# A change to a kernel

A Trainium2 kernel in raw Bass. Each change is traced through the code before it is run; then its result is given, and at the end why.

## The inputs

From the reference program:

~~~python
D_MODEL = 2048
BATCH = 1
SEQ = 256
DEPTH = 1
POOL_WINDOWS = (2, 4, 8, 16)
POOL_GROUPS = 4
POOL_WIDTH = D_MODEL // 2
POOL_GROUP_DIM = POOL_WIDTH // POOL_GROUPS
GLA_HEADS = 4
GLA_KEY_DIM = D_MODEL // 2
GLA_VALUE_DIM = D_MODEL
GLA_HEAD_K = GLA_KEY_DIM // GLA_HEADS
GLA_HEAD_V = GLA_VALUE_DIM // GLA_HEADS
GLA_GATE_RANK = 16
GLA_GATE_TAU = 16.0
GLA_CHUNK = 64
D_FF = -(-8 * D_MODEL // (3 * 256)) * 256
N_BRANCHES = 2
EPS = 1e-6
IN_SIZES = (POOL_WIDTH, GLA_KEY_DIM, GLA_KEY_DIM, GLA_VALUE_DIM, GLA_GATE_RANK, GLA_VALUE_DIM, N_BRANCHES * D_MODEL)
D_IN = sum(IN_SIZES)
DEPTH_2 = 2
MEM_TOKENS = 256
ROPE_THETA = 10000.0
Q_BLOCK = 128
MLA_HEADS = D_MODEL // 256
QK_NOPE_DIM = 128
QK_ROPE_DIM = 64
QK_HEAD_DIM = QK_NOPE_DIM + QK_ROPE_DIM
V_HEAD_DIM = 128
Q_LORA_RANK = D_MODEL // 4
KV_LORA_RANK = D_MODEL // 8
MLA_WIDTH = MLA_HEADS * V_HEAD_DIM
CONV_WIDTH = D_MODEL // 4
CONV_K = 3
MEM_HEADS = 4
MEM_HEAD_DIM = D_MODEL // 16
def setup_inputs(seed=0):
    out = dict(first_inputs(seed))
    for name, value in second_inputs(seed + 1).items():
        if name != "x":
            out[name + "_2"] = value
    return out
def setup_inputs(seed=0):
    import zlib
    import numpy as np
    out = dict(_drawn_inputs(seed))
    spreads = {}
    factors = {'b_branch_gates': 8.0,
     'q_norm_g_2': 8.0,
     'kv_norm_g_2': 8.0,
     'mem_norm_g_2': 8.0,
     'post_norm_g_2': 3.627}
    for name, (base, spread) in spreads.items():
        noise = np.random.default_rng([zlib.crc32(name.encode()), seed]).standard_normal(out[name].shape)
        drawn = base * np.exp(spread * noise) if base else spread * noise
        out[name] = __import__('jax').numpy.asarray(drawn.astype(out[name].dtype))
    for name, factor in factors.items():
        out[name] = (out[name] * factor).astype(out[name].dtype)
    return out
~~~

## The kernel

This version passes the check below. Parts that the changes do not touch are left out, as marked.

~~~python
from contextlib import ExitStack
import numpy as np
import concourse.bass as bass
from concourse import mybir
F32 = mybir.dt.float32
F32R = mybir.dt.float32r
I32 = mybir.dt.int32
ACT = mybir.ActivationFunctionType
ALU = mybir.AluOpType
AX = mybir.AxisListType
T = 256
DM = 2048
EPS = 1e-6
NRAW, NSPLIT, AHEAD = 6, 4, 3
LAST, NLAST = "o13", 8
# ... lines 16 to 20 left out
TWO_PI = 6.283185307179586
# ... lines 22 to 35 left out
PARTS = ((0, 3), (3, 3), (6, 3), (9, 2))
# ... lines 37 to 67 left out
def weight_groups(a):
    k16 = range(16)
    out = []
    def add(name, act, w, c0, n=512, kts=k16, **more):
        out.append(Group(name, act, [(w[:, c0:c0 + n], n)], kts, **more))
# ... lines 73 to 81 left out
    for c in range(4):
# ... lines 83 to 85 left out
        add(f"yb{c}", "oT", a["w_branch_b"][0], 512 * c, ev=("d", 1))
    for c in range(4):
        add(f"wo{c}", "mixT", a["w_out"][0], 512 * c, ev=("a" if c == 3 else "d", 2))
    add("mk0", "memT", a["w_mk_2"][0], 0, gain="mem0", ev=("a", 2))
    add("mv0", "memT", a["w_mv_2"][0], 0, gain="mem0", ev=("a", 2))
    def gate_up(part):
        c0, n = PARTS[part]
        for c in range(c0, c0 + n):
            add(f"fg{c}", "x2T", a["w_ffn_gate"][0], 512 * c, ev=("a", 2))
            add(f"fu{c}", "x2T", a["w_ffn_up"][0], 512 * c)
    def down(part):
        c0, n = PARTS[part]
        rows = a["w_ffn_down"][0][c0 * 512:(c0 + n) * 512, :]
        for c in range(4):
            add(f"d{part}{c}", f"fT{part % 2}", rows, 512 * c, kts=range(4 * n), ev=("a", 1) if part == 0 else ("d", 2))
# ... lines 101 to 140 left out
class Plan:
    def __init__(self, groups):
        self.groups = groups
        self.g = {g.name: g for g in groups}
        self.first, self.end, self.evac, self.slabs, self.slab_at = {}, {}, {}, [], []
        self.split, self.loaded = [], []
        n, ev, ops, landed = 0, {"a": 0, "d": 0}, 0, [0] * NRAW
        for g in groups:
# ... lines 149 to 163 left out
            self.evac[g.name] = ev[g.ev[0]]
# ... lines 165 to 190 left out
ADDS, TURNS = (4, 6, 8, 11), 9
MEM_FROM, MEM_LOADS, MEM_SPLITS = ("d30", "o00"), ((-16, -15, 6, 10), (4, 5, 14, 20)), ((1, 5, 12, 16), (8, 12, 20, 26))
ROUNDS = ((56, 60, 63, 69), (70, 74, 77, 81), (96, 100, 103, 107), (118, 122, 125, 129), (140, 144, 147, 151),
          (158, 162, 165, 169))
# ... lines 195 to 201 stand in the diff
class Waits:
    def __init__(self, engine):
        self.engine, self.seen = engine, {}
    def wait_ge(self, sem, value):
        if self.seen.get(id(sem), 0) < value:
            self.seen[id(sem)] = value
            self.engine.wait_ge(sem, value)
class Memory:
    pass
def buffers(nc, ctx):
    m = Memory()
    base = 1152
    def at(name, shape, off, dt=F32):
        return nc.alloc_sbuf_tensor_at(name, shape, dt, offset=base + int(off * 1024))
# ... lines 216 to 219 left out
    m.pb = {i: ctx.enter_context(nc.psum_tensor(f"pb{i}", [128, 512], F32)) for i in (4, 5, 6, 7)}
# ... lines 221 to 262 left out
    m.mixT = halves("mixT", 16, RB, RB + 16)
# ... lines 264 to 274 left out
    m.memA = [halves("memA0", 8, RA, RA + 16), halves("memA1", 8, RA + 8, 208)]
    m.memB = [halves("memB0", 8, RC + 44, RC + 60), halves("memB1", 8, RC + 52, RC + 68)]
    m.memS = [[at(f"memS{n}{i}", [128, 4, T], o) for i, o in enumerate((first, 4.5))] for n, first in ((0, 196), (1, 208))]
    m.facc = at("facc", [128, 2, DM], RC + 16)
    m.FST = [at(f"fst{i}", [128, 2, 512], RC + 32 + 4 * i) for i in range(2)]
# ... lines 280 to 285 stand in the diff
    m.qT = [halves(f"qT{i}", 2, RC + 16 + 4 * i, RC + 18 + 4 * i) for i in range(2)]
    m.qTr = [halves(f"qTr{i}", 1, RC + 24 + 2 * i, RC + 25 + 2 * i) for i in range(2)]
    m.kT = [halves(f"kT{i}", 2, RC + 28 + 4 * i, RC + 30 + 4 * i) for i in range(2)]
    m.qmT = halves("qmT", 4, RC + 28, RC + 32)
    m.mkS = halves("mkS", 4, RC + 36, RC + 40)
# ... lines 291 to 307 left out
    m.acts = {"hT": m.hT, "paT": m.paT, "mixT": m.mixT, "memT": m.memT, "x2T": m.x2T, "fT0": m.fT[0], "fT1": m.fT[1],
# ... lines 309 to 343 left out
    return next(i for i, (_, end) in enumerate(PIECES) if k < end)
def ready(p, act, k, layer):
# ... lines 346 to 350 left out
    if act == "mixT":
        return "mix_l", k // 2 + 1
    if act in ("memT", "memA", "memB"):
        return "mem_l", k // 4 + 1 if act == "memT" else {"memA": 4, "memB": 20}[act] + k + 1
# ... lines 355 to 360 left out
def sync_program(nc, s, m, a, cst, cpool, gains, out, p):
# ... lines 362 to 377 left out
    def spread(dst, src):
        e.dma_start(dst[:, :], src.broadcast_to([128, DM])).then_inc(s["d_bc"], 16)
    def memory_again(n):
        for c in range(4):
            yield p.first[MEM_FROM[n]] + MEM_LOADS[n][c]
            if n:
                w.wait_ge(s["mm"], p.end["mv1"])
# ... lines 385 to 390 stand in the diff
        e.dma_start(m.poolM[:, :, :, :].rearrange("p a g t -> p (a g t)"), cpool).then_inc(s["d_pm"], 16)
        yield 13
        e.dma_start(m.wpool[:, :, :], a["w_pool"][0].rearrange("g (c p) d -> p (g c) d", p=128)).then_inc(s["d_wp"], 16)
        yield 30
# ... lines 395 to 401 left out
        for n in range(8):
# ... lines 403 to 406 left out
            else:
                yield p.end[f"g{'ab'[br]}{c - 1}"] + 2
                w.wait_ge(s["ev_d"], p.evac[f"g{'ab'[br]}{c - 1}"])
# ... lines 410 to 414 left out
        w.wait_ge(s["av_m"], 8)
        for h in range(2):
            e.dma_start(m.posi[:, h:h + 1], a["positions_2"][0:1, h * 128:(h + 1) * 128].rearrange("a p -> p a")
                        ).then_inc(s["d_pos"], 16)
        e.dma_start(m.invf[:, :], cst[:, C_INV:C_INV + 32]).then_inc(s["d_pos"], 16)
# ... lines 420 to 426 stand in the diff
            e.dma_start(m.X[:, :, part(c)], x_in[:, :, part(c)]).then_inc(s["d_x"], 16)
        yield p.end["d20"] + 1
        w.wait_ge(s["mm"], p.end["mv0"])
        spread(m.BC2, a["norm_ffn_post"])
# ... lines 431 to 455 left out
    for half in range(2):
        for c in range(4):
            w.wait_ge(s["xr"], 24 + 4 * half + c + 1)
            e.dma_start(o[:, half, part(c)], m.X[:, half, part(c)]).then_inc(s["d_out"], 16)
def gpsimd_program(nc, s, m, p):
# ... lines 461 to 469 left out
    def last_part(dst, bc, loads):
        w.wait_ge(s["d_bc"], loads)
        for half in range(2):
            e.tensor_tensor(dst[:, half, part(3)], dst[:, half, part(3)], bc[:, part(3)], ALU.mult).then_inc(s["scl"], 1)
# ... lines 474 to 481 left out
    w.wait_ge(s["ev_a"], p.evac["wo3"])
# ... lines 483 to 487 left out
    for l in range(2):
# ... lines 489 to 491 left out
        if l == 0:
            inverse_root("lay0")
            w.wait_ge(s["ev_a"], p.evac["o03"])
# ... lines 495 to 499 left out
def tensor_program(nc, s, m, p):
# ... lines 501 to 503 left out
    bank = {}
    def free(b):
        if b in bank:
            w.wait_ge(s[bank[b][0]], bank[b][1])
    def turn(b, j, src):
        w.wait_ge(s["d_id"], 16)
        for half in range(2):
            o = j * T + half * 128
            ins = e.transpose(pb[b][:, o:o + 128], src[half], ident[:, :])
        return ins
    def turn_pair(b, src, f0):
        for j in range(2):
            ins = turn(b, j, [src[:, half, (f0 + j) * 128:(f0 + j + 1) * 128] for half in range(2)])
        return ins
    def row_sums(at0, src, sem, value, done, stat):
        yield at0
        free(5)
        w.wait_ge(s["nh"], 2)
        w.wait_ge(s[sem], value)
        for half in range(2):
            ins = e.matmul(pb[5][:, half:half + 1], src[:, half * 128:half * 128 + 128], m.ones, start=True, stop=True)
        ins.then_inc(s[done], 1)
        bank[5] = ("st_v", RS[stat])
    def pool(c):
        for i in range(2):
            ft0 = 4 * c + 2 * i
            yield POOL[c] + i
            free(4 + i)
            w.wait_ge(s["ev_a"], p.evac[f"p{c}"])
            w.wait_ge(s["d_pm"], 16)
            for f in range(2):
# ... lines 535 to 537 left out
                ins = e.matmul(pb[4 + i][:, o + 128:o + T], late, win[:, 1, 128:T], start=False, stop=True,
                               skip_group_check=True)
            ins.then_inc(s["pool_m"], 1)
        for i in range(2):
# ... lines 542 to 545 left out
            for f in range(2):
                o, cols = pb[4 + i][:, f * T:(f + 1) * T], slice(f * 128, (f + 1) * 128)
                for h in range(2):
# ... lines 549 to 551 left out
                    ins = e.matmul(o, wh[:, cols], dl, start=False, stop=(h == 1))
            ins.then_inc(s["pool_m"], 1)
            bank[4 + i] = ("paT_l", 2 * j + 2)
    def decay():
        for i in range(4):
# ... lines 557 to 559 left out
            free(b)
            w.wait_ge(s["ev_d"], p.evac["g"])
# ... lines 562 to 564 left out
            bank[b] = ("la_d", 3 * i + 1)
    def qk_turns(h):
        for i in range(2):
            yield (p.end[f"qk{h}"] + 8 if h else QK0) + 2 * i
            free(6 + i)
            w.wait_ge(s["ev_a"], p.evac[f"qk{h}"])
            for j in range(2):
                cols = slice((2 * i + j) * 128, (2 * i + j + 1) * 128)
                blocks = [m.ring[h % 2][:, half, cols] for half in range(2)]
                ins = turn(6 + i, j, blocks[::-1] if i else blocks)
            ins.then_inc(s["qk_t"], 1)
            bank[6 + i] = ("qk_c", 2 * h + i + 1)
    def head(h):
        V, E = m.HV[h], m.E
        at0 = p.end[f"v{h}"]
        yield at0 + 2
        free(4)
        w.wait_ge(s["la_d"], 16)
        w.wait_ge(s["d_cm"], 32)
        for half in range(2):
            for ft in range(2):
                c0, o = h * 256 + ft * 128, half * 256 + ft * 128
                ins = e.matmul(pb[4][:, o:o + 128], m.la[:, half, c0:c0 + 128], m.cM[:, half * 128:half * 128 + 128],
                               start=True, stop=True)
        ins.then_inc(s["sc_m"], 1)
        bank[4] = ("g_c", 2 * h + 1)
        for i in range(2):
            yield at0 + 22 + i
            free(4 + i)
            w.wait_ge(s["e_m"], 16 * h + 16)
            for j in range(4):
                for ft in range(2):
                    ins = e.matmul(pb[4 + i][:, j * 128:j * 128 + 128], E[:, 4 * i + j, 0, ft, :], E[:, 4 * i + j, 1, ft, :],
                                   start=(ft == 0), stop=(ft == 1))
            ins.then_inc(s["lev_m"], 1)
            bank[4 + i] = ("at_d", 9 * h + 1 + 2 * i)
        yield at0 + 31
        w.wait_ge(s["at_d"], 9 * h + 9)
        w.wait_ge(s["ev_d"], p.evac[f"v{h}"])
        for half, of in ((0, ((0, 0),)), (1, ((2, 0), (1, 1)))):
            for i, (block, rows) in enumerate(of):
                for n, (x, y) in enumerate(((0, 0), (0, 1), (1, 0))):
                    ins = e.matmul(pb[4 + half][:, :], m.ATS[x][:, block, :], V[y][:, rows, :], start=(i == 0 and n == 0),
                                   stop=(block < 2 and n == 2))
            ins.then_inc(s["av_m"], 1)
        bank[4], bank[5] = ("on_d", 2 * h + 1), ("on_d", 2 * h + 2)
        for i in range(2):
            yield at0 + 36 + i
            free(6 + i)
# ... lines 614 to 620 stand in the diff
            w.wait_ge(s["mix_d"], c + 1)
            turn_pair(6 + i, m.ring[2 * (c % 2)], 2 * i).then_inc(s["mix_t"], 1)
            bank[6 + i] = ("mix_l", 2 * c + i + 1)
    def mk_turns(l):
        for i in range(2):
            yield p.end[f"mk{l}"] + (2, 9)[l] + 2 * i
            free(6 + i)
            w.wait_ge(s["ev_a"], p.evac[f"mk{l}"])
            turn_pair(6 + i, m.MST[l], 2 * i).then_inc(s["mk_t"], 1)
            bank[6 + i] = ("mk_c", 2 * l + i + 1)
    def residual_turns(r, ats):
        for i in range(8):
            yield ats[i]
            b, c = 6 + i % 2, i // 2
            free(b)
# ... lines 636 to 648 stand in the diff
            yield at0 + i
            free(6 + i)
            w.wait_ge(s["ev_a"], p.evac[f"{name}{l}"])
            if name == "kv":
                w.wait_ge(s["kv_s"], 2 * l + 2)
            turn_pair(6 + i, S, 2 * i).then_inc(s[f"{name}_t"], 1)
            bank[6 + i] = (f"{name}_l", (l * n + i + 1) * 2)
    def attention(l, r, which):
        idx = 2 * (6 * l + r)
        if which == 0:
            j = r % 2
            for ln in range(2):
                free(4 + ln)
            if r < 2:
                w.wait_ge(s["qm_l"], 2 * l + r + 1)
                w.wait_ge(s["mk_l"], l + 1)
                w.wait_ge(s["ev_a"], p.evac[f"mv{l}"])
                for ln in range(2):
                    h = 2 * r + ln
                    for qh in range(2):
# ... lines 669 to 671 left out
                        ins = e.matmul(o, m.qmT[1][:, h, qs], m.mkS[0][:, h, :], start=False, stop=True)
                    ins.then_inc(s["sc"], 1)
            else:
# ... lines 675 to 677 left out
                w.wait_ge(s["ev_d"], p.evac[f"ukv{l}{r - 2}"])
                (qh_, ql_), (kh_, kl_) = m.qT[j], m.kT[j]
                for ln in range(2):
                    for qh in range(2):
# ... lines 682 to 686 left out
                        ins = e.matmul(o, m.qTr[j][ln][:, 0, qs], m.kpeT[1][:, 0, :], start=False, stop=True)
                    ins.then_inc(s["sc"], 1)
        if which == 1:
            for ln in range(2):
                free(6 + ln)
                w.wait_ge(s["ex"], 2 * (idx + ln) + 2)
                for kk in range(2):
                    ins = turn(6 + ln, kk, [m.P[ln][:, qh, kk * 128:kk * 128 + 128] for qh in range(2)])
                ins.then_inc(s["pt_t"], 1)
                bank[6 + ln] = ("pt_c", idx + ln + 1)
        if which == 2:
            for ln in range(2):
                h = 2 * r + ln if r < 2 else 2 * (r - 2) + ln
                w.wait_ge(s["pt_c"], idx + ln + 1)
                for qh in range(2):
                    for kk in range(2):
                        v = m.mv[l][:, kk, h * 128:h * 128 + 128] if r < 2 else m.vt[:, kk, h, :]
                        ins = e.matmul(pb[4 + ln][:, qh * 128:qh * 128 + 128], m.PT[ln][:, kk, qh * 128:qh * 128 + 128], v,
                                       start=(kk == 0), stop=(kk == 1))
                ins.then_inc(s["pv"], 1)
                bank[4 + ln] = ("ys", 2 * (idx + ln) + 2)
        if which == 3:
            for ln in range(2):
                free(6 + ln)
                w.wait_ge(s["ys"], 2 * (idx + ln) + 2)
                turn(6 + ln, 0, [m.P[ln][:, qh, 0:128] for qh in range(2)]).then_inc(s["yt_t"], 1)
                bank[6 + ln] = ("y_l", idx + ln + 1)
    def uq_turn(l, j):
        S = m.S2[S2_OF[f"uq{j}"]]
        free(6)
        w.wait_ge(s["ev_a"], p.evac[f"uq{l}{j}"])
        for f in range(2):
            ins = turn(6, f, [S[:, half, f * 192:f * 192 + 128] for half in range(2)])
        ins.then_inc(s["uq_t"], 1)
        bank[6] = ("uq_l", 4 * l + j + 1)
    def uqr_turn(l, j):
        free(7)
        w.wait_ge(s["rp"], RP[f"uq{l}{j}"])
        turn(7, 0, [m.rope_o[:, half, :] for half in range(2)]).then_inc(s["uqr_t"], 1)
        bank[7] = ("uqr_l", 2 * (4 * l + j + 1))
    def layer(l):
# ... lines 728 to 731 left out
        free(7)
        w.wait_ge(s["rp"], RP[f"kv{l}"])
        turn(7, 0, [m.kpd[:, half, :] for half in range(2)]).then_inc(s["kp_t"], 1)
        bank[7] = ("kp_l", l + 1)
        for i in range(2):
            yield L + 50 + 2 * i
            free(6 + i)
            w.wait_ge(s["ev_a"], p.evac[f"qm{l}"])
            turn_pair(6 + i, m.S2[S2_OF["qm"]], 2 * i).then_inc(s["qm_t"], 1)
            bank[6 + i] = ("qm_l", 2 * l + i + 1)
# ... lines 742 to 765 left out
        for i in range(2):
            yield L + 171 + 2 * i
            free(6 + i)
            w.wait_ge(s["ev_d"], p.evac[f"xi{l}"])
            turn_pair(6 + i, m.S2[0], 2 * i).then_inc(s["u_t"], 1)
            bank[6 + i] = ("u_c", 2 * l + i + 1)
        for i in range(2):
            yield L + 186 + i
            free(6 + i)
            w.wait_ge(s["ev_d"], p.evac[f"gb{l}_"])
            turn_pair(6 + i, m.gates[2], 2 * i).then_inc(s["gb_t"], 1)
            bank[6 + i] = ("gbm", 2 * l + i + 1)
    def background():
        yield from row_sums(20, m.xsum, "xrd", 5, "xss", "x")
        yield from pool(0)
        yield from pool(1)
        yield from decay()
# ... lines 783 to 795 stand in the diff
                yield from mk_turns(1)
            yield from layer(l)
    w.wait_ge(s["warm"], 1)
    for _ in range(9):
        e.matmul(pb[4][:, :], m.warm[:, 0:128], m.warm[:, :], start=True, stop=True)
# ... lines 801 to 803 left out
    for i, g in enumerate(p.groups):
# ... lines 805 to 808 left out
        for k in g.kts:
# ... lines 810 to 813 left out
            if k == g.kts[0] and i >= 2:
                before = p.groups[i - 2]
                w.wait_ge(s[f"ev_{before.ev[0]}"], p.evac[before.name])
# ... lines 817 to 821 left out
            elif g.act in ("fT0", "fT1"):
                w.wait_ge(s["f_l"], 2 * PARTS[int(g.name[1])][0] + k // 2 + 1)
            else:
                sem, value = ready(p, g.act, k, layer_of)
                w.wait_ge(s[sem], value)
# ... lines 827 to 831 left out
            at0 = (n - p.slabs[j][2]) * g.n
            c = slice(at0, at0 + g.n)
            first, last = k == g.kts[0], k == g.kts[-1]
            if g.swap:
                o = acc[0:96, 0, 0:T]
                hs, ls = (x[:, 6 * at0:6 * at0 + 96] for x in (h, l))
                e.matmul(o, hs, ah[:, kk, :], start=first, stop=False)
                e.matmul(o, ls, ah[:, kk, :], start=False, stop=False)
                ins = e.matmul(o, hs, al[:, kk, :], start=False, stop=last)
            elif n == 0:
                for x, y, sem in ((ah, h, "hi"), (al, h, "hT_l"), (ah, l, "lo")):
                    w.wait_ge(s[sem], 1)
                    for half in range(2):
                        ins = e.matmul(acc[:, half, :], x[:, 0, half * 128:half * 128 + 128], y[:, c], start=(sem == "hi"),
                                       stop=False)
            elif g.name.startswith("ukv"):
                for b in range(2):
                    o, c = acc[:, 0, b * T:(b + 1) * T], slice(at0 + b * 128, at0 + b * 128 + 128)
# ... lines 850 to 852 left out
                c = slice(at0 + 256, at0 + 512)
                for half in range(2):
# ... lines 855 to 857 left out
                    ins = e.matmul(o, al[:, kk, t], h[:, c], start=False, stop=last, skip_group_check=True)
            else:
                for half in range(1 if g.name == LAST else 2):
# ... lines 861 to 864 left out
                    ins = e.matmul(o, al[:, kk, t], h[:, c], start=False, stop=last)
            if g.name != LAST:
                ins.then_inc(s["mm"], 1)
            elif last:
                ins.then_inc(s["half"], 1)
# ... lines 870 to 881 left out
def scalar_program(nc, s, m, xT, lead, p):
# ... lines 883 to 890 left out
    e.activation(m.first, m.ones, ACT.Copy).then_inc(s["sq0"], 1)
    def squares(src, into):
        n = 1
        for d in src.shape[1:]:
# ... lines 895 to 898 left out
        e.activation(m.junk[:, 0:n], src, ACT.Square, accum_out=into).then_inc(s["sq"], 1)
    def view(b, n=2):
        return m.pb[b][:, 0:n * T].rearrange("p (n t) -> p n t", t=T)
    def high_gain(b, dst, k0, gname, g0, sem):
        w.wait_ge(s["d_gain"], 16)
        for j in range(2):
            e.activation(dst[:, k0 + j, :], view(b)[:, j, :], ACT.Copy, scale=m.gcol(gname, g0 + j)).then_inc(s[sem], 1)
    def taken(i, name, dst, func=ACT.Copy, scale=None, n=512):
        acc = m.pm[p.groups.index(p.g[name]) % 2]
        w.wait_ge(s["mm"], p.end[name])
        for half in range(2):
            e.activation(dst[:, half, 0:n], acc[:, half, 0:n], func, scale=m.rs[scale][:, half:half + 1]
# ... lines 911 to 916 left out
    def out_last(name, dst):
        acc = m.pm[p.groups.index(p.g[name]) % 2]
        for half in range(2):
            e.activation(dst[:, half, part(3)], acc[:, half, :], ACT.Copy).then_inc(s["ev_a"], 1)
# ... lines 921 to 941 left out
        before = {"uq0": ("kv_t", l + 1), "uq1": ("qm_t", 2 * l + 2), "uq2": ("uq_t", 4 * l + 2),
                  "uq3": ("uq_t", 4 * l + 3)}[key]
# ... lines 944 to 998 left out
    def layer(l):
# ... lines 1000 to 1107 left out
        for i in range(2):
# ... lines 1109 to 1111 left out
            e.activation(m.uT[l][:, 2 * i:2 * i + 2, :], view(6 + i), ACT.Copy).then_inc(s["u_c"], 1)
        for i in range(2):
# ... lines 1114 to 1116 left out
            e.activation(m.yT[0][:, 8 + 2 * i:10 + 2 * i, :], m.cT[l][:, 2 * i:2 * i + 2, :], ACT.Copy
# ... lines 1118 to 1134 left out
    def background():
        for k in range(16):
            yield k - 1 if k < 2 else k // 2
            w.wait_ge(s[f"d_t{piece(k)}"], 16)
            e.activation(m.hT[0][:, k, :], m.xT[:, k, :], ACT.Copy, scale=m.lead[:, k:k + 1]).then_inc(s["hT_h"], 1)
# ... lines 1140 to 1142 left out
        def pooled(c):
            for i in range(2):
# ... lines 1145 to 1147 left out
                e.activation(m.dT[0][:, ft0:ft0 + 2, :], view(4 + i), ACT.Copy).then_inc(s["dT_h"], 1)
# ... lines 1149 to 1152 left out
        for i in range(2):
# ... lines 1154 to 1156 left out
            e.activation(m.wpS[0][:, 4 * i:4 * i + 4, :], m.wpool[:, 4 * i:4 * i + 4, :], ACT.Copy).then_inc(s["wp_h"], 1)
# ... lines 1158 to 1165 left out
        e.activation(m.wguS[:, :], m.wgu[:, :], ACT.Copy).then_inc(s["gu"], 1)
        yield p.end["g"]
        w.wait_ge(s["mm"], p.end["g"])
        e.activation(m.glrT[:, :], m.pm[0][0:96, 0, 0:T], ACT.Copy).then_inc(s["g_h"], 1)
# ... lines 1170 to 1174 left out
        for h in range(4):
            yield p.end[f"qk{h}"] if h else QK0 - 4
            if h >= 2:
                w.wait_ge(s["qk_t"], 2 * h - 2)
                w.wait_ge(s["dg"], 2 * h - 2)
# ... lines 1180 to 1185 left out
            for i in range(2):
# ... lines 1187 to 1190 left out
                e.activation((m.HQ, m.HK)[i][h][:, :, :, :].rearrange("p h f t -> p f h t"),
                             view(6 + i).rearrange("p f (h t) -> p f h t", h=2), ACT.Copy).then_inc(s["qk_c"], 1)
# ... lines 1193 to 1195 left out
            for half in range(2):
                e.activation(m.HV[h][0][:, half, :], acc[:, half, :], ACT.Copy, scale=m.rs["x"][:, half:half + 1]
                             ).then_inc(s["v_h"], 1)
            yield p.end[f"v{h}"] + 3
            w.wait_ge(s["sc_m"], h + 1)
            if h:
                w.wait_ge(s["sd"], 17 * h)
            G = m.pb[4][:, :].rearrange("p (h f t) -> p h f t", h=2, f=2)
            e.activation(m.G[:, 0:2, :, :], G, ACT.Copy).then_inc(s["g_c"], 1)
            w.wait_ge(s["g_c"], 2 * h + 1)
            e.activation(m.G[:, 2, :, :], m.G[:, 0, :, :], ACT.Copy).then_inc(s["g_c"], 1)
            for n, (l, _) in enumerate(WORKED):
                yield p.end[f"v{h}"] + 7 + n
                w.wait_ge(s["sd"], 17 * h + DIFFS[l or 7])
                X = m.E[:, l, 0:2, :, :] if l != 6 else m.E[:, l, 1:2, :, :]
                e.activation(X, X, ACT.Exp).then_inc(s["sc_e"], 1)
            yield p.end[f"r{h}"]
            if h >= 2:
                w.wait_ge(s["oT_t"], 2 * h - 2)
            taken(0, f"r{h}", m.ring[2 + h % 2], ACT.Silu, "x")
            yield p.end[f"v{h}"] + 27
            w.wait_ge(s["at_d"], 9 * h + 8)
            if h:
                w.wait_ge(s["av_m"], 2 * h)
            e.activation(m.ATS[0][:, :, :], m.AT[:, :, :], ACT.Copy).then_inc(s["a_h"], 1)
            yield p.end[f"v{h}"] + 32
            for half in range(2):
                w.wait_ge(s["av_m"], 2 * h + half + 1)
                squares(m.pb[4 + half][:, :], m.ssq[f"h{h}"][:, half:half + 1])
            for i in range(2):
                yield p.end[f"v{h}"] + 37 + i
                w.wait_ge(s["oT_t"], 2 * h + i + 1)
                high_gain(6 + i, m.oT[h][0], 2 * i, "gla", 2 * i, "oT_h")
        for c in range(4):
            for br in range(2):
                yield p.end[f"g{'ab'[br]}{c}"] + 2
                G = m.ring[2 * (c % 2) + br]
# ... lines 1233 to 1242 stand in the diff
                                 ).then_inc(s["rp_a"], 1)
        for c in range(2):
            yield p.end[f"wo{c}"]
            out_squares(f"wo{c}", "wo", c)
        for c in range(4):
# ... lines 1248 to 1250 left out
            e.activation(m.memT[0][:, 4 * c:4 * c + 4, :], m.memR[c][:, :, :], ACT.Copy).then_inc(s["mem_h"], 1)
# ... lines 1252 to 1264 left out
        for i in range(2):
            yield p.end["mk0"] + 3 + 2 * i
            w.wait_ge(s["mk_t"], i + 1)
            e.activation(m.mkT[0][:, 2 * i:2 * i + 2, :], view(6 + i), ACT.Copy).then_inc(s["mk_c"], 1)
# ... lines 1269 to 1271 left out
        yield p.end["mv0"]
        taken(0, "mv0", m.mv[0], scale="mem")
        for q, (c0, n) in enumerate(PARTS):
            for c in range(c0, c0 + n):
# ... lines 1276 to 1290 stand in the diff
                    acc = m.pm[p.groups.index(p.g[f"d0{c}"]) % 2]
                    w.wait_ge(s["mm"], p.end[f"d0{c}"])
                    w.wait_ge(s["xr"], 8)
                    e.activation(m.facc[:, :, part(c)], acc[:, :, :], ACT.Copy).then_inc(s["ev_a"], 1)
        for c in range(4):
            yield from memory_high(0, c)
            yield p.end[f"d3{c}"] + (c < 3)
            w.wait_ge(s["ev_d"], p.evac[f"d3{c}"])
# ... lines 1299 to 1305 left out
    for j, (g, kts, _) in enumerate(p.slabs):
# ... lines 1307 to 1314 left out
        elif j >= NSPLIT:
            w.wait_ge(s["mm"], p.slab_end(j - NSPLIT))
        if g.swap:
            e.activation(six(h, len(kts)), once(r, len(kts)), ACT.Copy).then_inc(s["hi"], 1)
        elif g.gain is None:
            n = len(kts) * g.n
            e.activation(h[:, 0:n], r[:, 0:n], ACT.Copy).then_inc(s["hi"], 1)
        else:
            for i, k in enumerate(kts):
                c = slice(i * g.n, (i + 1) * g.n)
                e.activation(h[:, c], r[:, c], ACT.Copy, scale=m.gcol(g.gain, k)).then_inc(s["hi"], 1)
    while due <= p.steps:
        due = next(bg, p.steps + 1)
def vector_program(nc, s, m, p):
    e = nc.vector
    w = Waits(e)
# ... lines 1331 to 1336 stand in the diff
                        ).then_inc(s[sem], 1)
    def low_gain(b, dst, k0, gname, g0, after, value, sem):
        w.wait_ge(s["d_gain"], 16)
        w.wait_ge(s[after], value)
        for j in range(2):
            e.scalar_tensor_tensor(dst[1][:, k0 + j, :], view(b)[:, j, :], m.gcol(gname, g0 + j),
                                   dst[0][:, k0 + j, :].bitcast(F32), ALU.mult, ALU.subtract).then_inc(s[sem], 1)
    def variance(name, width, squares, four=True):
        src = m.ssq[name]
        w.wait_ge(s["sq"], squares)
        if four:
            e.tensor_reduce(m.sum[name], src.rearrange("p (h c) -> p h c", h=2), AX.X, ALU.add).then_inc(s["st_r"], 1)
            red[0] += 1
            w.wait_ge(s["st_r"], red[0])
            src = m.sum[name]
        e.tensor_scalar(m.var[name], src, 1.0 / width, EPS, ALU.mult, ALU.add).then_inc(s["st_v"], 1)
    def squares_added(sq, out, sem, done, ats):
        yield ats[0]
        w.wait_ge(s[sem], 2)
        e.tensor_tensor(sq[:, 0:4, :], sq[:, 0:4, :], sq[:, 4:8, :], ALU.add).then_inc(s[done], 1)
        yield ats[1]
        w.wait_ge(s[sem], 4)
# ... lines 1359 to 1368 left out
    def token_variance(name, sem):
        w.wait_ge(s[sem], 1)
# ... lines 1371 to 1373 left out
    def scaled_out(name, dst, c, bc, loads, squares):
# ... lines 1375 to 1377 left out
        for half in range(2):
            e.tensor_tensor(dst[:, half, part(c)], acc[:, half, :], bc[:, part(c)], ALU.mult).then_inc(s["ev_d"], 1)
    def add(r, tag, src, cs):
        for half in range(2):
            e.scalar_tensor_tensor(m.X[:, half, cs], src[:, half, cs], m.rs[tag][:, half:half + 1], m.X[:, half, cs],
                                   ALU.mult, ALU.add).then_inc(s["xr"], 1)
    def last_halves():
        acc, src = banks(LAST), m.ssq["lay1"].rearrange("p (h c) -> p h c", h=2)
        w.wait_ge(s["sq"], SQ["o12"])
        e.tensor_reduce(m.sum["lay1"], src[:, :, 0:3], AX.X, ALU.add).then_inc(s["st_r"], 1)
# ... lines 1388 to 1391 left out
        for half in range(2):
# ... lines 1393 to 1396 left out
            e.tensor_tensor(m.WO2[:, half, part(3)], acc[:, half, :], m.BC3[:, part(3)], ALU.mult).then_inc(s["ev_d"], 1)
            w.wait_ge(s["rstd"], RS[f"lay1{half}"])
            w.wait_ge(s["ev_d"], p.evac[LAST] - 1 + half)
            for c in range(4):
                e.scalar_tensor_tensor(m.X[:, half, part(c)], m.WO2[:, half, part(c)], m.rs["lay1"][:, half:half + 1],
                                       m.X[:, half, part(c)], ALU.mult, ALU.add).then_inc(s["xr"], 1)
    def low_x(r, i, gname):
        dst = (m.x2T, m.xT3, m.xT3)[r]
        low_gain(6 + i % 2, dst, 2 * i, gname, 2 * i, "xt_h", 16 * r + 2 * i + 2, "xt_l")
    def residual(l, tag, src, before):
        r, F = l + 1, p.first[BETWEEN[l]]
        for c in range(4):
# ... lines 1409 to 1416 left out
            add(r, tag, src, part(c))
# ... lines 1418 to 1422 left out
    def memory_low(n, c):
# ... lines 1424 to 1430 left out
        for k in range(4):
            w.wait_ge(s["mem_h"], 16 * n + 4 + 4 * c + k + 1)
            e.scalar_tensor_tensor(piece[1][:, c % 2 * 4 + k, :], m.memS[n][c % 2][:, k, :], m.gcol("mem1", 4 * c + k),
                                   piece[0][:, c % 2 * 4 + k, :].bitcast(F32), ALU.mult, ALU.subtract
                                   ).then_inc(s["mem_l"], 1)
    def rope(src, dst, heads, first):
        x1, x2 = src
        d1, d2 = dst
# ... lines 1439 to 1442 left out
        w.wait_ge(s["rp_a"], 2)
        w.wait_ge(s["rp"], first)
        e.tensor_tensor(v[0], x1, cb, ALU.mult).then_inc(s["rp"], 1)
        e.tensor_tensor(v[1], x2, sb, ALU.mult).then_inc(s["rp"], 1)
        e.tensor_tensor(v[2], x2, cb, ALU.mult).then_inc(s["rp"], 1)
        e.tensor_tensor(v[3], x1, sb, ALU.mult).then_inc(s["rp"], 1)
        w.wait_ge(s["rp"], first + 2)
        e.tensor_tensor(d1, v[0], v[1], ALU.subtract).then_inc(s["rp"], 1)
        w.wait_ge(s["rp"], first + 4)
        e.tensor_tensor(d2, v[2], v[3], ALU.add).then_inc(s["rp"], 1)
    def rope_tables():
        n = [0]
        def step(fn, *args):
            if n[0]:
                w.wait_ge(s["rp"], n[0])
            fn(*args).then_inc(s["rp"], 1)
# ... lines 1459 to 1470 left out
        rest, src = TWO_PI, an
        for i, bits in enumerate((8, 18, 29, 48)):
            c = float(np.floor(rest * 2.0 ** bits + 0.5) / 2.0 ** bits) if bits < 48 else float(np.float32(rest))
            rest -= c
            for part_of in (qh, ql):
                step(e.scalar_tensor_tensor, r, part_of, -c, src, ALU.mult, ALU.add)
                src = r
# ... lines 1478 to 1526 left out
    def uq_rope(l, j):
        S = m.S2[S2_OF[f"uq{j}"]][:, :, 0:384].rearrange("p a (h d) -> p a h d", h=2)
# ... lines 1529 to 1533 left out
    def layer(l):
# ... lines 1535 to 1549 left out
        e.tensor_copy(m.kpd[:, :, 64:128], m.kpd[:, :, 0:64]).then_inc(s["rp"], 1)
# ... lines 1551 to 1603 left out
        for ft in range(4):
# ... lines 1605 to 1607 left out
            c0, c1, c2 = (m.gcol(f"conv{l}", 4 * i + ft) for i in range(3))
# ... lines 1609 to 1612 left out
            before, after = (strided(m.uT[l], ft * T + o, (d, 2), (1, 127)) for o, d in ((1, 127), (0, 129)))
# ... lines 1614 to 1652 left out
        e.scalar_tensor_tensor(D, R[:, :, 0:256], 1.0 / 16.0, R[:, :, 256:512], ALU.mult, ALU.mult).then_inc(s["dg"], 1)
        w.wait_ge(s["dg"], 2 * h + 1)
        e.tensor_reduce(m.diag, D, AX.X, ALU.add).then_inc(s["dg"], 1)
    def head(h):
        at0 = p.end[f"v{h}"]
        E, AT, G = m.E, m.AT, m.G
# ... lines 1659 to 1667 left out
        for n, (l, mm) in enumerate(WORKED):
# ... lines 1669 to 1672 left out
            if l == 7:
                end, middle = (G[:, b, :, c:c + 1].broadcast_to([128, 2, 64]) for b, c in ((0, 0), (1, 63)))
                e.tensor_tensor(E[:, 7, 0, :, 0:64], end, G[:, 0, :, 0:64], ALU.subtract).then_inc(s["sd"], 1)
                w.wait_ge(s["sd"], 17 * h + DIFFS[0])
                e.tensor_tensor(E[:, 7, 0, :, 64:128], E[:, 0, 0, :, 64:128], end, ALU.add).then_inc(s["sd"], 1)
                e.tensor_copy(E[:, 7, 1, :, 0:64], G[:, 1, :, 0:64]).then_inc(s["sd"], 1)
                e.tensor_tensor(E[:, 7, 1, :, 64:128], G[:, 1, :, 64:128], middle, ALU.add).then_inc(s["sd"], 1)
                continue
            if l != 6:
                to = strided(G, 256 + mm - 1, (257, 2), (2 * mm, 128 // mm), (0, mm))
                e.tensor_tensor(key_columns(E, l, mm), to, woven(G, 256, mm), ALU.subtract).then_inc(s["sd"], 1)
            if l == 0:
                e.tensor_copy(query_columns(E, l, mm), woven(G, 0, mm)).then_inc(s["sd"], 1)
            else:
                since = strided(G, mm, (255, 2), (2 * mm, 128 // mm), (0, mm))
                e.tensor_tensor(query_columns(E, l, mm), woven(G, 0, mm), since, ALU.subtract).then_inc(s["sd"], 1)
        for n, (l, mm) in enumerate(WORKED):
            if n % 2 == 0:
                yield at0 + 13 + n
            w.wait_ge(s["qk_c"], 2 * h + 2)
            w.wait_ge(s["sc_e"], 8 * h + n + 1)
# ... lines 1694 to 1699 left out
            if l == 6:
                e.tensor_copy(ke, keys).then_inc(s["e_m"], 1)
            else:
                e.tensor_tensor(ke, ke, keys, ALU.mult).then_inc(s["e_m"], 1)
            e.tensor_tensor(qe, qe, queries, ALU.mult).then_inc(s["e_m"], 1)
        n = 9 * h
        for i in range(2):
            yield at0 + 23 + i
            w.wait_ge(s["d_cm"], 32)
            w.wait_ge(s["lev_m"], 2 * h + i + 1)
            w.wait_ge(s["dg"], 2 * h + 2)
            if h:
                w.wait_ge(s["at_d"], n)
            k = (4, 3)[i]
            e.tensor_tensor(m.TMP[:, 4 * i:4 * i + k, :], m.pb[4 + i][:, 0:128 * k].rearrange("p (l t) -> p l t", l=k),
                            m.cMask[:, 512 * i:512 * i + 128 * k].rearrange("p (l t) -> p l t", l=k), ALU.mult
                            ).then_inc(s["at_d"], 1)
        if h:
            w.wait_ge(s["a_h"], h)
        e.tensor_scalar(AT[:, 2, :], m.pb[5][:, 384:512], 1.0 / 16.0, None, ALU.mult).then_inc(s["at_d"], 1)
        w.wait_ge(s["at_d"], n + 2)
        e.tensor_reduce(m.AC[:, :], m.TMP[:, :, :].rearrange("p l t -> p t l"), AX.X, ALU.add).then_inc(s["at_d"], 1)
        yield at0 + 25
        for half in range(2):
            w.wait_ge(s["at_d"], n + 4)
            e.tensor_tensor(AT[:, half, :], m.AC[:, :], m.cM[:, 256 + 128 * half:384 + 128 * half], ALU.mult
                            ).then_inc(s["at_d"], 1)
            w.wait_ge(s["at_d"], n + 5 + 2 * half)
            e.scalar_tensor_tensor(AT[:, half, :], m.ident[:, :], m.diag[:, half:half + 1], AT[:, half, :], ALU.mult, ALU.add
                                   ).then_inc(s["at_d"], 1)
        yield at0 + 28
        w.wait_ge(s["a_h"], h + 1)
        if h:
            w.wait_ge(s["av_m"], 2 * h)
        e.tensor_tensor(m.ATS[1][:, :, :], AT[:, :, :], m.ATS[0][:, :, :].bitcast(F32), ALU.subtract).then_inc(s["at_d"], 1)
        R = m.ring[2 + h % 2]
        for half in range(2):
            yield at0 + 32 + half
# ... lines 1738 to 1741 left out
            w.wait_ge(s["ev_a"], p.evac[f"r{h}"])
            e.scalar_tensor_tensor(R[:, half, :], m.pb[4 + half][:, :], m.rs[f"h{h}"][:, half:half + 1], R[:, half, :],
                                   ALU.mult, ALU.mult).then_inc(s["on_d"], 1)
        for i in range(2):
            yield at0 + 37 + i
            low_gain(6 + i, m.oT[h], 2 * i, "gla", 2 * i, "oT_h", 4 * h + 2 * i + 2, "oT_l")
    def pooled(c):
        for i in range(2):
            ft0, j = 4 * c + 2 * i, 2 * c + i
            yield POOL[c] + 1 + i
            low(4 + i, m.dT, ft0, 2, "dT_h", j + 1, "dT")
# ... lines 1753 to 1756 left out
    def decay():
# ... lines 1758 to 1770 left out
        for i in range(4):
# ... lines 1772 to 1774 left out
            e.tensor_tensor(lo, lo, m.latmp[:, i, :], ALU.subtract).then_inc(s["la_d"], 1)
    def background():
        w.wait_ge(s["d_t0"], 16)
        for k in range(16):
            yield k - 1 if k < 2 else k // 2
            w.wait_ge(s["hT_h"], k + 1)
            e.scalar_tensor_tensor(m.hT[1][:, k, :], m.xT[:, k, :], m.lead[:, k:k + 1], m.hT[0][:, k, :].bitcast(F32),
                                   ALU.mult, ALU.subtract).then_inc(s["hT_l"], 1)
# ... lines 1783 to 1785 left out
        for i in range(2):
            yield POOL[0] - 3 + i
            w.wait_ge(s["wp_h"], i + 1)
            e.tensor_tensor(m.wpS[1][:, 4 * i:4 * i + 4, :], m.wpool[:, 4 * i:4 * i + 4, :],
                            m.wpS[0][:, 4 * i:4 * i + 4, :].bitcast(F32), ALU.subtract).then_inc(s["wp_l"], 1)
# ... lines 1791 to 1793 left out
        e.tensor_tensor(m.wguS[32:64, :], m.wgu[32:64, :], m.wguS[32:64, :].bitcast(F32), ALU.subtract).then_inc(s["gu"], 1)
        yield p.end["g"] + 1
        w.wait_ge(s["g_h"], 1)
        e.tensor_tensor(m.glrT[64:96, :], m.pm[0][64:96, 0, 0:T], m.glrT[64:96, :].bitcast(F32), ALU.subtract
                        ).then_inc(s["ev_d"], 1)
# ... lines 1799 to 1803 left out
        for c in range(4):
            for br in range(2):
                name = f"g{'ab'[br]}{c}"
                yield p.end[name]
                acc, G = banks(name), m.ring[2 * (c % 2) + br]
                w.wait_ge(s["mm"], p.end[name])
# ... lines 1810 to 1817 stand in the diff
            for br in range(2):
                name = f"y{'ab'[br]}{c}"
                yield p.end[name]
                acc, G = banks(name), m.ring[2 * (c % 2) + br]
                w.wait_ge(s["mm"], p.end[name])
                w.wait_ge(s["sig"], 2 * c + br + 1)
                e.tensor_tensor(G[:, :, :], acc[:, :, :], G[:, :, :], ALU.mult).then_inc(s["ev_d"], 1)
            yield p.end[f"yb{c}"] + 1
            G0, G1 = m.ring[2 * (c % 2)], m.ring[2 * (c % 2) + 1]
            w.wait_ge(s["ev_d"], p.evac[f"yb{c}"])
# ... lines 1828 to 1836 stand in the diff
            if c == 1:
                for i in range(4):
                    yield 501 + 2 * i
                    w.wait_ge(s["mem_h"], i + 1)
                    e.tensor_tensor(m.memT[1][:, 4 * i:4 * i + 4, :], m.memR[i][:, :, :],
                                    m.memT[0][:, 4 * i:4 * i + 4, :].bitcast(F32), ALU.subtract).then_inc(s["mem_l"], 1)
# ... lines 1843 to 1848 left out
        for c in range(4):
# ... lines 1850 to 1852 left out
            w.wait_ge(s["ev_d"], p.evac["wo2"])
# ... lines 1854 to 1861 left out
        for q, (c0, n) in enumerate(PARTS):
            for c in range(c0, c0 + n):
                yield p.end[f"fu{c}"]
                acc, S = banks(f"fu{c}"), m.FST[c % 2]
                w.wait_ge(s["mm"], p.end[f"fu{c}"])
                w.wait_ge(s["ev_a"], p.evac[f"fg{c}"])
# ... lines 1868 to 1876 stand in the diff
                    if d == 3:
                        yield from memory_low(0, c)
                    yield p.end[name]
                    acc = banks(name)
                    w.wait_ge(s["mm"], p.end[name])
                    if d == 1:
                        w.wait_ge(s["ev_a"], p.evac[f"d0{c}"])
                    else:
                        w.wait_ge(s["ev_d"], p.evac[f"d{d - 1}{c}"])
                    for half in range(2):
                        e.tensor_tensor(m.facc[:, half, part(c)], acc[:, half, :], m.facc[:, half, part(c)], ALU.add
                                        ).then_inc(s["ev_d"], 1)
# ... lines 1889 to 1898 left out
        yield from residual(1, "lay0", m.WO2, ("ev_d", p.evac["o02"]))
# ... lines 1900 to 1904 left out
    for j, (g, kts, _) in enumerate(p.slabs):
# ... lines 1906 to 1911 left out
        if g.swap:
            e.tensor_tensor(six(l, len(kts)), once(r, len(kts)), six(h, len(kts)).bitcast(F32), ALU.subtract
                            ).then_inc(s["lo"], 1)
        elif g.gain is None:
            n = len(kts) * g.n
            e.tensor_tensor(l[:, 0:n], r[:, 0:n], h[:, 0:n].bitcast(F32), ALU.subtract).then_inc(s["lo"], 1)
        else:
            w.wait_ge(s["d_gain"], 16)
            for i, k in enumerate(kts):
                c = slice(i * g.n, (i + 1) * g.n)
                e.scalar_tensor_tensor(l[:, c], r[:, c], m.gcol(g.gain, k), h[:, c].bitcast(F32), ALU.mult, ALU.subtract
# ... lines 1923 to 1980 left out
~~~

## The check

Each version is built for the chip and then run in the instruction-level simulator with its race detector on. The run must end, and the outputs must be finite and agree with the reference within bounds. A version can fail by a data race, a semaphore race, a deadlock, NaN or inf, wrong values, a read of memory that it has not written, or a refusal by the build. The simulator fills memory that was never written with NaN and refuses most reads of bytes that still belong to an earlier tile.

## Change 1, to the kernel above

~~~diff
--- before.py
+++ after.py
@@ -195,7 +195,7 @@
 UQ_N, UQ_R = (71, 91, 113, 135), (79, 95, 117, 139)
 S2_OF = {"ql": 0, "kv": 1, "qm": 0, "uq0": 1, "uq1": 0, "uq2": 0, "uq3": 0, "gc": 0}
 SEMAPHORES = """mm hi lo ev_a ev_d nh sq st_r st_v rstd scl sq0 warm xsq xrd xss msq mrd mss hT_h hT_l pool_m wp_h wp_l dT_h dT paT_h paT_l gu g_h la_m la_d la_a qk_t
-qk_c sc_m g_c sd sc_e e_m lev_m dg v_h at_d a_h av_m on_d oT_t oT_h oT_l sig mix_d mix_t mix_h mix_l mem_h mem_l rp rp_a xr xt_t
+qk_c sc_m g_c sd sc_e e_m lev_m dg v_h at_d a_h av_m on_d oT_t oT_h oT_l sig mix_d mx_r mix_t mix_h mix_l mem_h mem_l rp rp_a xr xt_t
 xt_h xt_l mk_t mk_c f_t f_h f_l fs_d sc mx ex rl pt_t pt_c pv ys yt_t y_h y_l ql_t ql_h ql_l kv_t kv_h kv_l kp_t kp_c qm_t
 qm_c qm_l mk_h mk_l kp_l uq_t uq_c uq_l uqr_t uqr_c uqr_l kv_s uk_c u_t u_c cv_d gb_t gbm c_h c_l half d_id d_t0 d_t1 d_t2 d_t3 d_t4 d_t5 d_t6 d_gain d_pm d_wp d_wgu d_bg
 d_cm d_bi0 d_bi1 d_bc d_pos d_m0 d_m1 d_m2 d_m3 d_x d_out""".split() + [f"raw{i}" for i in range(NRAW)]
@@ -280,6 +280,7 @@
     m.fT = [halves("fT0", 12, RA, RA + 12), halves("fT1", 12, RC + 40, RC + 52)]
     m.BC2 = at("BC2", [128, DM], RA + 24)
     m.xT3 = halves("xT3", 16, RB, RB + 16)
+    m.turned = at("turned", [128, 4, T], 4.5)
     m.yT = halves("yT", 16, RA, RA + 16)
     m.qlT = halves("qlT", 4, RA + 8, RA + 24)
     m.kvT = halves("kvT", 2, RA + 6, RA + 22)
@@ -385,6 +386,8 @@
                 w.wait_ge(s["yt_t"], 12)
             if c >= 2:
                 w.wait_ge(s["mem_l"], 16 * n + 4 + 4 * (c - 1))
+            elif n == 0 and c == 1:
+                w.wait_ge(s["f_l"], 22)
             e.dma_start(m.memS[n][c % 2][:, :, :], a["memT"][:, 4 * c:4 * c + 4, :]).then_inc(s[f"d_m{c}"], 16)
     def background():
         yield 9
@@ -420,7 +423,7 @@
         for c in range(4):
             yield 483 + 3 * c
             w.wait_ge(s["mm"], p.end["yb3"])
-            w.wait_ge(s["mix_t"], 8)
+            w.wait_ge(s["mix_t"], 2)
             e.dma_start(m.memR[c][:, :, :], a["memT"][:, 4 * c:4 * c + 4, :]).then_inc(s[f"d_m{c}"], 16)
         for c in range(4):
             yield 495 + 3 * c
@@ -614,7 +617,8 @@
             w.wait_ge(s["on_d"], 2 * h + 2)
             turn_pair(6 + i, m.ring[2 + h % 2], 2 * i).then_inc(s["oT_t"], 1)
             bank[6 + i] = ("oT_l", 4 * h + 2 * i + 2)
-    def mix_turns(c):
+    def mix_turns():
+        c = 3
         for i in range(2):
             yield p.end[f"yb{c}"] + 5 + i
             free(6 + i)
@@ -636,13 +640,6 @@
             w.wait_ge(s["xr"], 8 * r + 2 * c + 2)
             turn_pair(b, m.X, 2 * i).then_inc(s["xt_t"], 1)
             bank[b] = ("xt_l", 16 * r + 2 * i + 2)
-    def ffn_turns(c):
-        for i in range(2):
-            yield p.end[f"fu{c}"] + 3 + i
-            free(6 + i)
-            w.wait_ge(s["ev_d"], p.evac[f"fu{c}"])
-            turn_pair(6 + i, m.FST[c % 2], 2 * i).then_inc(s["f_t"], 1)
-            bank[6 + i] = ("f_l", 2 * c + i + 1)
     def lat_turns(l, name, n, at0):
         S = m.S2[S2_OF[name]]
         for i in range(n):
@@ -783,13 +780,10 @@
         for h in range(4):
             yield from qk_turns(h)
             yield from head(h)
-        for c in range(4):
-            yield from mix_turns(c)
+        yield from mix_turns()
         yield from row_sums(522, m.msum, "mrd", 5, "mss", "mem")
         yield from mk_turns(0)
         yield from residual_turns(0, [p.end["wo3"] + 21 + i for i in range(8)])
-        for c in range(11):
-            yield from ffn_turns(c)
         for l in range(2):
             yield from residual_turns(l + 1, [p.first[BETWEEN[l]] + TURNS + 2 * i for i in range(8)])
             if l:
@@ -1233,10 +1227,14 @@
                 w.wait_ge(s["ev_d"], p.evac[f"g{'ab'[br]}{c}"])
                 e.activation(G[:, :, :], G[:, :, :], ACT.Sigmoid).then_inc(s["sig"], 1)
             for i in range(2):
-                yield p.end[f"yb{c}"] + 6 + i
+                yield p.end[f"yb{c}"] + (6 if c == 3 else 11) + i
                 w.wait_ge(s["av_m"], 8)
-                w.wait_ge(s["mix_t"], 2 * c + i + 1)
-                e.activation(m.mixT[0][:, 4 * c + 2 * i:4 * c + 2 * i + 2, :], view(6 + i), ACT.Copy).then_inc(s["mix_h"], 1)
+                if c == 3:
+                    w.wait_ge(s["mix_t"], i + 1)
+                else:
+                    w.wait_ge(s["mx_r"], c + 1)
+                e.activation(m.mixT[0][:, 4 * c + 2 * i:4 * c + 2 * i + 2, :],
+                             view(6 + i) if c == 3 else m.turned[:, 2 * i:2 * i + 2, :], ACT.Copy).then_inc(s["mix_h"], 1)
                 if c == 3:
                     w.wait_ge(s["rp"], 17 + 4 * i)
                     e.activation((m.sinT, m.cosT)[i][:, :, :], (m.rtmp[0][:, 1, :, :], m.rtmp[3][:, 0, :, :])[i], ACT.Sin
@@ -1276,15 +1274,16 @@
                 yield p.end[f"fg{c}"]
                 w.wait_ge(s["rstd"], RS["r0"])
                 if c >= 2:
-                    w.wait_ge(s["f_t"], 2 * c - 2)
+                    w.wait_ge(s["f_t"], c - 1)
                 taken(0, f"fg{c}", m.FST[c % 2], ACT.Silu, "r0")
                 for i in range(2):
-                    yield p.end[f"fu{c}"] + 4 + i
+                    yield p.end[f"fu{c}"] + 10 + i
                     k = 4 * (c - c0) + 2 * i
                     w.wait_ge(s["mm"], p.end["mv0"] if q < 2 else p.end[f"d{q - 2}3"])
                     w.wait_ge(s["sq"], SQ["r0"])
-                    w.wait_ge(s["f_t"], 2 * c + i + 1)
-                    e.activation(m.fT[q % 2][0][:, k:k + 2, :], view(6 + i), ACT.Copy).then_inc(s["f_h"], 1)
+                    w.wait_ge(s["f_t"], c + 1)
+                    e.activation(m.fT[q % 2][0][:, k:k + 2, :], m.turned[:, 2 * i:2 * i + 2, :], ACT.Copy
+                                 ).then_inc(s["f_h"], 1)
             if q == 1:
                 for c in range(4):
                     yield p.end[f"d0{c}"]
@@ -1331,6 +1330,19 @@
     red = [0]
     def view(b, n=2):
         return m.pb[b][:, 0:n * T].rearrange("p (n t) -> p n t", t=T)
+    def turn(src, at0, sem):
+        for row in range(4):
+            of = src[32 * row:32 * row + 32, :, :].rearrange("p h (k r c) -> p h k r c", r=4, c=32)
+            for r in range(4):
+                if r % 2 == 0:
+                    yield at0 + 2 * row + r // 2
+                to = m.turned[32 * r:32 * r + 32, :, :].rearrange("p k (h a t) -> p h k a t", h=2, a=4)
+                ins = e.transpose(to[:, :, :, row, :], of[:, :, :, r, :])
+        ins.then_inc(s[sem], 1)
+    def low_turned(i, dst, k0, after, value, sem):
+        w.wait_ge(s[after], value)
+        e.tensor_tensor(dst[1][:, k0:k0 + 2, :], m.turned[:, 2 * i:2 * i + 2, :], dst[0][:, k0:k0 + 2, :].bitcast(F32),
+                        ALU.subtract).then_inc(s[sem], 1)
     def low(b, dst, k0, n, after, value, sem):
         w.wait_ge(s[after], value)
         e.tensor_tensor(dst[1][:, k0:k0 + n, :], view(b, n), dst[0][:, k0:k0 + n, :].bitcast(F32), ALU.subtract
@@ -1810,8 +1822,6 @@
                 w.wait_ge(s[f"d_bi{br}"], 16 * c + 16)
                 w.wait_ge(s["qk_t"], 8)
                 w.wait_ge(s["oT_t"], 8)
-                if c >= 2:
-                    w.wait_ge(s["mix_t"], 2 * c - 2)
                 for half in range(2):
                     e.scalar_tensor_tensor(G[:, half, :], acc[:, half, :], m.rs["x"][:, half:half + 1], m.BI[br][:, :],
                                            ALU.mult, ALU.add).then_inc(s["ev_d"], 1)
@@ -1828,9 +1838,14 @@
             e.tensor_tensor(G0[:, :, :], G0[:, :, :], G1[:, :, :], ALU.add).then_inc(s["mix_d"], 1)
             if c == 3:
                 yield from rope_tables()
-            for i in range(2):
-                yield p.end[f"yb{c}"] + 6 + i
-                low(6 + i, m.mixT, 4 * c + 2 * i, 2, "mix_h", 2 * c + i + 1, "mix_l")
+                for i in range(2):
+                    yield p.end[f"yb{c}"] + 6 + i
+                    low(6 + i, m.mixT, 4 * c + 2 * i, 2, "mix_h", 2 * c + i + 1, "mix_l")
+            else:
+                yield from turn(G0, p.end[f"yb{c}"] + 2, "mx_r")
+                for i in range(2):
+                    yield p.end[f"yb{c}"] + 12 + i
+                    low_turned(i, m.mixT, 4 * c + 2 * i, "mix_h", 2 * c + i + 1, "mix_l")
         for c in range(3):
             yield p.end[f"wo{c}"]
             scaled_out(f"wo{c}", m.WO, c, m.BC, 16, SQ[f"wo{c}"])
@@ -1868,9 +1883,10 @@
                 for half in range(2):
                     e.scalar_tensor_tensor(S[:, half, :], acc[:, half, :], m.rs["r0"][:, half:half + 1], S[:, half, :],
                                            ALU.mult, ALU.mult).then_inc(s["ev_d"], 1)
+                yield from turn(S, p.end[f"fu{c}"] + 1, "f_t")
                 for i in range(2):
-                    yield p.end[f"fu{c}"] + 4 + i
-                    low(6 + i, m.fT[q % 2], 4 * (c - c0) + 2 * i, 2, "f_h", 2 * c + i + 1, "f_l")
+                    yield p.end[f"fu{c}"] + 11 + i
+                    low_turned(i, m.fT[q % 2], 4 * (c - c0) + 2 * i, "f_h", 2 * c + i + 1, "f_l")
             for d in ((1,) if q == 2 else (2, 3) if q == 3 else ()):
                 for c in range(4):
                     name = f"d{d}{c}"
~~~

### Trace

1. Hunks in order.
 - SEMAPHORES gains `mx_r`.
 - `m.turned` is a new [128,4,256] F32 tensor at offset 4.5, 4 KiB per partition.
 - `memory_again` adds a wait `f_l` 22 for n=0, c=1.
 - The memR load wait drops from `mix_t` 8 to 2.
 - `mix_turns` serves only c=3; `ffn_turns` and its eleven calls vanish.
 - Scalar reads `m.turned` instead of banks 6/7, waiting on `mx_r` or `f_t`; the FST reuse wait becomes `f_t` c-1.
 - Vector gains `turn` and `low_turned`, loses the `mix_t` wait before the gate evacuation, and calls `turn` on ring buffer G0 and on FST buffer S.

2. Index map of `turn`. For `src` [128,2,512], `of` is [32, h2, k4, r4, c32], so a slice at r is [32,2,4,32]. `to` is [32, h2, k4, a4, t32], and a slice at `row` is also [32,2,4,32]. For row=0, r=0, tokens 0..31 of each half and features 128k..128k+31 go to partitions 0..31, columns h*128+0..31. For row=2, r=3, features 128k+96+c go to partition 96+c, column h*128+64+t. For row=3, r=3, the last blocks go to partitions 96..127, columns h*128+96+t. This is the layout `turn_pair` gave: feature 128k+partition, tokens by half. The Trainium skill says the Vector transpose works in 32×32 blocks, SBUF to SBUF, and every block here is one. Operands are F32 in SBUF with partition starts at multiples of 32. Values would be right.

3. Semaphore totals. `mx_r` gets one increment for each of c=0,1,2, and Scalar waits for c+1, so 1, 2, 3. `mix_t` now comes only from c=3, twice, and Scalar waits for 1 and 2; the memR wait for 2 matches. `f_t` gets one per c, 11 in all, and Scalar waits for c+1, last 11. FST reuse at c=2 waits for 1, meaning turn 0 is finished; at c=10 it waits for 9, meaning turn 8. `mix_h`/`mix_l` still total 8 and `f_h`/`f_l` still total 22. Every count is reachable.

4. Can a schedule point come too late and stall? For ffn, the turn sits at fu+1..fu+8, Scalar copies at fu+10 and fu+11, and the low parts at fu+11 and fu+12. A following gate group ends at fu+16. After fu5, d00 has `kts=range(12)`, so it ends at about fu+12, still not before Scalar's fu+11. For mix, the turn sits at yb+2..+9, copies at +11 and +12, lows at +12 and +13. The first reader of mixT, wo0, follows yb3, and c=3 keeps its old timing. No cycle shows.

5. Reuse of `turned` itself. Does turn c+1 overwrite bytes Scalar still reads? `low_turned` waited for `mix_h` 2c+2 (or `f_h` 2c+2), which Scalar raises after both copies, and the next turn follows on Vector. Does `low_turned` read its own engine's fresh writes? Its `mix_h` wait follows Scalar's `mx_r` wait, so the read is ordered through Scalar.

6. Shared bytes. memS[0][1] is also at 4.5. Its first DMA is c=1 of n=0, and the new wait `f_l` 22 comes only after the last `low_turned` for c=10. At first[d30]-15 that point is past fu10+12, because the d2 groups lie between. memS[1][1] loads later still. Other tenants of 4.5..8.5 before the mix phase stand in left-out lines, so nothing is concluded about them.

7. Removed PE work. Banks 6/7 after c=3 hold `("mix_l", 7)` and `("mix_l", 8)`, then the mk and residual entries. With ffn_turns gone, the layer-0 residual finds `("xt_l", ...)` entries that are reached. The removed `mix_t` 2c-2 wait guarded PE's reading of the ring; for c=2 the reader is now Vector's own turn 0, earlier in the same queue. It guarded a write after a read, and Vector's `mix_h` wait for c=0 now covers turn 0's reads through Scalar.

8. The removed calls also carried two waits on producers: `w.wait_ge(s["mix_d"], c + 1)` and `w.wait_ge(s["ev_d"], p.evac[f"fu{c}"])`. Who carries them now? For c=0, Vector issues
 `e.tensor_tensor(G0[:, :, :], G0[:, :, :], G1[:, :, :], ALU.add).then_inc(s["mix_d"], 1)`
 at yb0+1, and then `yield from turn(G0, p.end[f"yb{c}"] + 2, "mx_r")`. Inside `turn` there are only `yield at0 + 2 * row + r // 2` and `e.transpose(...)`, with no `wait_ge`. The first transpose reads G0[0:32], which the add has just written. The wait before the add, `ev_d` at evac[yb0], covers the multiply, not the add. For c=1 and 2 it is the same, and no printed Vector line waits on `mix_d` at all.

9. Does something between them order it indirectly? The yield lets slab splits run, which need Scalar's `hi`. Scalar's slab wait is `mm` at `slab_end(j - NSPLIT)`, so it proves matmuls of four slabs back, which used `lo` pieces Vector made before this add. PE's wait for a group's evacuation names group i-2 and `ev_d`, not `mix_d`. With a gap of one step, no chain through another engine reaches the add. Part of the slab loop's waits is left out, but such a wait would have to name a later event than those.

10. Does same-queue order suffice? The Trainium skill's Vector page says the DRAIN does not make a same-engine read after write safe and that a semaphore is needed; its measured stale cases are a scalar operand and a tile's tail read right behind its writer, and an intervening Vector op removes them on silicon. That is not an ordering a race detector can rely on. The kernel's own lines behave accordingly: `dg` 2h+1 before the reduce of D, `st_r` before the variance, `sd` before E level 7, and `ev_d` before facc is read again several groups later.

11. The ffn call repeats it. For c=0, both halves of S are written by `scalar_tensor_tensor(...).then_inc(s["ev_d"], 1)` at the end of fu0, then `turn(S, p.end[...] + 1, "f_t")` reads both halves of FST[0]. No `ev_d` wait follows those two increments. Middle trip c=5 and last trip c=10 are alike: the later waits in d1/d2 come after the turn.

12. Weighing. Layout, counts, reuse of `turned`, and the memS overlap close. The fault met first is Vector's transpose of ring[0] at yb0+2 reading the add's output with no wait on `mix_d`, followed by the same in every FST turn. Values in the simulator would probably be right, so the detector is what should report it. The forecast is a data race on the ring buffer; the remaining doubt is whether the detector takes Vector's queue order as sufficient.

Verdict before the run: it fails with a data race (chance of passing: 17 in 100).

### Result

The version failed with a data race.

~~~text
RaceCondition: Single-core race (core 0)
READ(stg0_126) without proper synchronization with prior op WRITE(stg0_126) which is DVE instruction #425, but this READ is only synchronized with DVE instructions through #423.
Prior Instruction I-18087 : DVE TensorTensor wait:S[ev_d]>=15 out=[dt.float32@stg0_126_set:[[1024, 128], [1, 1024]]] in=[dt.float32@stg0_126_set:[[1024, 128], [1, 1024]], dt.float32@stg1_127_set:[[1024, 128], [1, 1024]]] op=AluOpType.add  update:S[mix_d]++1
Current Instruction I-18088 : DVE StreamTranspose out=[dt.float32@turned_177_set:[[1024, 32], [128, 2], [256, 4], [1, 32]]] in=[dt.float32@stg0_126_set:[[1024, 32], [128, 8], [1, 32]]] 
~~~

## Trying a fix

Step 8 found this: instruction #425, I-18087, is the add raising `mix_d`, and the transpose I-18088 reads `stg0_126` with Vector synchronized only through #423. A wait on the add must precede `turn`. Step 11's FST transpose has the same slip and needs its `ev_d` wait.

~~~diff
--- before.py
+++ after.py
@@ -1843,4 +1843,5 @@
                     low(6 + i, m.mixT, 4 * c + 2 * i, 2, "mix_h", 2 * c + i + 1, "mix_l")
             else:
+                w.wait_ge(s["mix_d"], c + 1)
                 yield from turn(G0, p.end[f"yb{c}"] + 2, "mx_r")
                 for i in range(2):
@@ -1884,4 +1885,5 @@
                     e.scalar_tensor_tensor(S[:, half, :], acc[:, half, :], m.rs["r0"][:, half:half + 1], S[:, half, :],
                                            ALU.mult, ALU.mult).then_inc(s["ev_d"], 1)
+                w.wait_ge(s["ev_d"], p.evac[f"fu{c}"])
                 yield from turn(S, p.end[f"fu{c}"] + 1, "f_t")
                 for i in range(2):
~~~

Each wait names increments issued earlier on Vector's own queue, so both are reachable and add no cycle. They also place the previous `low_turned` reads before `turned` is overwritten. Scalar still passes on the transposes through `mx_r` and `f_t`. The main remaining doubt is the left-out tenants of offset 4.5, which the first race may have hidden, and left-out waits on the smaller `mix_t` and `f_t` totals. A pass is more likely than not. Chance of passing: 77 in 100.

The patched version passed the check.

The run confirms that both waits are reachable and that the detector is content; the patched version was not run on a chip. The patch cures the fault and keeps the move to Vector. Each wait stands before `turn`'s first `yield`, so any slab splits due before that step also come after the producer's completion. The `ev_d` hunk was not tested alone. The forecast's doubts about offset 4.5 and remaining waits were guesses at left-out lines.

## Why change 1 failed

The deciding rule is the Trainium skill's Vector engine page: a DRAIN does not make a same-engine read after write safe. Before the change, TensorE's `mix_turns` and `ffn_turns` waited for the producer; Vector's own read of the ring buffers in the add stood behind its `ev_d` wait.

Harm on a chip is unclear. The page's measured stale tail is about 32 bf16 columns. The first transpose stops at column 927 of 1024, and an intervening Vector op removed the staleness there.

The trace in hindsight. The forecast was right, by the right cause. Step 8 decided it, by following the removed `mix_d` wait to its missing successor. One wording is false: step 8's "there are only" `yield` and `e.transpose` overlooks `ins.then_inc(s[sem], 1)`, which is an increment and not a wait, so the finding stands. The counts recheck: 3, 2, 11, 8 and 22, and bank entries 7 and 8. Step 9 rested partly on left-out slab waits; the message settles it for the mix turn. Step 4's group order and step 6's other tenants also rest on left-out lines. Step 12's doubt about queue order is settled. Step 11's second race was never reported by a run; the patched version closes it with the `ev_d` wait.

To carry over. When work moves from one engine to the engine that produced its input, list the waits deleted with the old reader and check that the new reader is still ordered after the producer's completion, by a wait or an explicit drain of its own or through another engine, because program order on Vector does not count as that.
